# A change to a kernel

A Trainium2 kernel in Tile for eight cores. Each change is traced through the code before it is run; then its result is given, and at the end why.

## The inputs

From the reference program:

~~~python
D_MODEL = 1024
BATCH = 1
SEQ = 2048
DEPTH = 1
EXPAND = 2
D_MIX = EXPAND * D_MODEL
W_CONF = D_MIX // 2
W_HYENA = D_MIX - W_CONF
N_GROUPS_CONF = 8
N_GROUPS_HYENA = 8
CONF_KERNEL = 31
HYENA_ORDER = 2
HYENA_SHORT_KERNEL = 3
FILTER_EMB_DIM = 33
FILTER_ORDER = 64
FILTER_SIN_W = 1.0
DECAY_TARGET = 1e-2
FAST_DECAY_PCT = 0.3
SLOW_DECAY_PCT = 1.5
NORM_EPS = 1e-5
D_IN_PROJ = 3 * W_CONF + (HYENA_ORDER + 1) * W_HYENA + W_HYENA
SPLIT_IDX = [W_CONF, 2 * W_CONF, 3 * W_CONF, 3 * W_CONF + (HYENA_ORDER + 1) * W_HYENA]
kernel_name = "hybrid_conformer_hyena_block"
_first_inputs = setup_float32
_narrow_inputs = setup_float32
~~~

The reference program's inputs, by name, type and shape, before any split over the cores:

~~~text
x: bfloat16 [1, 2048, 1024]
norm_g: bfloat16 [1, 1024]
w_in: bfloat16 [1, 1024, 7168]
conf_dw_w: bfloat16 [1, 31, 1024]
conf_dw_b: bfloat16 [1, 1024]
conf_ln_g: bfloat16 [1, 1024]
conf_ln_b: bfloat16 [1, 1024]
hy_short_w: bfloat16 [1, 3, 3072]
hy_short_b: bfloat16 [1, 3072]
filt_w1: bfloat16 [1, 33, 64]
filt_b1: bfloat16 [1, 64]
filt_freq1: bfloat16 [1, 64]
filt_w2: bfloat16 [1, 64, 64]
filt_b2: bfloat16 [1, 64]
filt_freq2: bfloat16 [1, 64]
filt_w3: bfloat16 [1, 64, 64]
filt_b3: bfloat16 [1, 64]
filt_freq3: bfloat16 [1, 64]
filt_w_out: bfloat16 [1, 64, 2048]
hy_deltas: bfloat16 [1, 2, 1024]
hy_skip: bfloat16 [1, 1024]
hy_norm_g: bfloat16 [1, 1024]
w_out: bfloat16 [1, 2048, 1024]
final_g: bfloat16 [1024]
~~~

## The kernel

This version passes the check below.

~~~python
import numpy as np
import ml_dtypes
import concourse.bass as bass
from concourse import mybir
from concourse.libnrt import PhysicalAddress, get_dma_mask_from_physical, logical_to_physical_core_id
BF = mybir.dt.bfloat16
F32 = mybir.dt.float32
AL = mybir.AluOpType
AF = mybir.ActivationFunctionType
NPBF = ml_dtypes.bfloat16
EPS = 1e-5
WIN = 98
NWIN = 21
GROUPS = [list(range(8))]
def input_shard_spec():
    return {}
def _consts():
    b = np.arange(128)
    k1 = np.arange(128)
    th = 2 * np.pi * np.outer(b, k1) / 128
    th16 = 2 * np.pi * np.outer(b, 16 + 32 * k1) / 4096
    C, S, C16, S16 = np.cos(th), np.sin(th), np.cos(th16), np.sin(th16)
    dft = np.stack([C, S, -S, C16, -S16, C16.T, -S16.T], axis=1)
    F1 = np.zeros((128, 16, 2, 128))
    Fi = np.zeros((128, 16, 2, 128))
    a = np.arange(16)
    for g in range(16):
        for bl in range(8):
            for j in range(16):
                ph = 2 * np.pi * ((8 * g + bl) * j / 4096 + a * j / 32)
                F1[bl * 16 + a, g, 0, bl * 16 + j] = np.cos(ph)
                Fi[bl * 16 + j, g, 0, bl * 16 + a] = np.cos(ph) * (1 if j == 0 else 2) / 4096
                if j == 0:
                    F1[bl * 16 + a, g, 1, bl * 16] = (-1.0) ** a
                    Fi[bl * 16, g, 1, bl * 16 + a] = (-1.0) ** a / 4096
                else:
                    F1[bl * 16 + a, g, 1, bl * 16 + j] = -np.sin(ph)
                    Fi[bl * 16 + j, g, 1, bl * 16 + a] = -2 * np.sin(ph) / 4096
    n = np.arange(128)
    kre, kim = np.arange(65), np.arange(1, 64)
    D1 = np.concatenate([np.cos(2 * np.pi * np.outer(n, kre) / 128), -np.sin(2 * np.pi * np.outer(n, kim) / 128)], 1)
    D2 = np.concatenate([-np.sin(2 * np.pi * np.outer(n, kre) / 128), np.cos(2 * np.pi * np.outer(n, kim) / 128)], 1)
    D2[:, 0] = 0
    D2[:, 64] = 0
    ere = np.where((kre == 0) | (kre == 64), 1.0, 2.0)
    i = np.arange(WIN)
    DI = np.concatenate([ere[:, None] * np.cos(2 * np.pi * np.outer(kre, i) / 128), -2 * np.sin(2 * np.pi * np.outer(kim, i) / 128)], 0) * (0.5 / 128)
    jt = np.arange(31)
    GA = np.concatenate([np.cos(2 * np.pi * np.outer(jt, kre) / 128), np.cos(2 * np.pi * np.outer(jt, kim) / 128)], 1)
    GB = np.concatenate([-np.sin(2 * np.pi * np.outer(jt, kre) / 128), np.sin(2 * np.pi * np.outer(jt, kim) / 128)], 1)
    L = 2048
    q = np.arange(128)
    order = np.concatenate([128 * (q % 16) + 8 * g + q // 16 for g in range(16)])
    t = np.linspace(0.0, 1.0, L).astype(np.float32)
    w = (2.0 * np.pi / L) * np.arange(L)
    f = np.linspace(1e-4, 15, 16)
    z = np.concatenate([t[:, None], np.cos(w[:, None] * f), -np.sin(w[:, None] * f)], 1)
    zT = z[order].T.astype(np.float32)
    tn = -t[order].astype(np.float64)
    parts, rest = [], tn
    for _ in range(3):
        p = rest.astype(NPBF)
        parts.append(p)
        rest = rest - p.astype(np.float64)
    tn3 = np.stack(parts)
    eye = np.eye(128)
    center = eye - 1 / 128
    ones = np.full((128, 128), 1 / 128)
    cst = np.concatenate([dft.reshape(128, -1), D1, D2, DI, eye, center, ones], 1)
    return dict(
        F1=F1.reshape(128, -1).astype(NPBF), Fi=Fi.reshape(128, -1).astype(NPBF), cst=cst.astype(NPBF),
        GAB=np.concatenate([GA, GB], 1).astype(NPBF), zT=zT, tn3=tn3.astype(NPBF),
    )
def kernel(tc, ins, outs):
    nc = tc.nc
    out = outs[0]
    cn = {k: nc.inline_tensor(np.ascontiguousarray(v), name="cn_" + k) for k, v in _consts().items()}
    pid = nc.partition_id()
    def ch(n=128):
        return bass.ds(pid * n, n)
    with (
        tc.sbuf_pool(name="cp", bufs=1) as cp,
        tc.sbuf_pool(name="wk", bufs=2) as wk,
        tc.psum_pool(name="pm", bufs=4) as pm,
        tc.psum_pool(name="pf", bufs=4) as pf,
        tc.tile_pool(name="dr", bufs=1, space=bass.MemoryType.DRAM) as dr,
    ):
        def mmt(name="mm"):
            return pm.tile([128, 512], F32, name="mm", tag="mm")
        def fft_t():
            return pf.tile([128, 512], F32, name="ft", tag="ft")
        P0, P1 = "natural_log_exp_and_others", "silu_and_others"
        ph_state = dict(pre=None, ins=[])
        def after(x, y, sync=False):
            cls = mybir.DependencyClass.Sync if sync else mybir.DependencyClass.NoSync
            tc.add_manual_dep(x.ins, y.ins.name, mybir.DependencyInfo(cls, mybir.DependencyReason.DATA), reason="order")
        def act_phase(name):
            p = nc.scalar.preload_act_table_set(name)
            for i in ph_state["ins"]:
                after(p, i)
            if ph_state["pre"] is not None:
                after(p, ph_state["pre"])
            ph_state["pre"], ph_state["ins"] = p, []
        def act(*args, **kw):
            i = nc.scalar.activation(*args, **kw)
            after(i, ph_state["pre"])
            ph_state["ins"].append(i)
            return i
        ngb = cp.tile([128, 1024], BF, name="ngb")
        nc.scalar.dma_start(out=ngb[:], in_=ins["norm_g"][0:1, :].broadcast_to([128, 1024]))
        tn3 = cp.tile([3, 2048], BF, name="tn3")
        nc.scalar.dma_start(out=tn3[:], in_=cn["tn3"][:, :])
        adl_b = cp.tile([3, 2, 128], BF, name="adl_b")
        nc.gpsimd.dma_start(out=adl_b[:], in_=ins["hy_deltas"][:, :, ch()].broadcast_to([3, 2, 128]))
        x_t = [cp.tile([128, 1024], BF, name=f"x{i}") for i in range(2)]
        for i in range(2):
            nc.sync.dma_start(out=x_t[i][:], in_=ins["x"][0, bass.ds(pid * 128 + 1024 * i, 128), :])
        NC1 = 7 * 128 + 256 + WIN
        cst = cp.tile([128, NC1 + 384], BF, name="cst")
        nc.sync.dma_start(out=cst[:, NC1:], in_=cn["cst"][:, NC1:])
        dft = cst[:, 0:896].rearrange("p (m k) -> p m k", m=7)
        D1, D2 = cst[:, 896:1024], cst[:, 1024:1152]
        DI = cst[:, 1152:1152 + WIN]
        ident, center, ones = (cst[:, NC1 + 128 * m:NC1 + 128 * m + 128] for m in range(3))
        epst = cp.tile([128, 1], F32, name="epst")
        nc.vector.memset(epst[:], EPS)
        zf = cp.tile([33, 256], F32, name="zf")
        nc.sync.dma_start(out=zf[:], in_=cn["zT"][:, bass.ds(pid * 256, 256)])
        fw_b = cp.tile([64, 192], BF, name="fw_b")
        nc.gpsimd.memset(fw_b[:, 0:64], 0.0)
        fp_b = cp.tile([64, 6], BF, name="fp_b")
        wall = cp.tile([128, 7, 8, 128], BF, name="wall")
        names = ["val", "gate", "cz", "x0", "x1", "v", "hz"]
        def load_w(nm, eng=nc.sync):
            s = names.index(nm)
            return eng.dma_start(
                out=wall[:, s],
                in_=ins["w_in"][0, :, bass.ds(pid * 128 + 1024 * s, 128)].rearrange("(k p) c -> p k c", p=128),
            )
        for l in range(3):
            eng = nc.gpsimd if l == 0 else nc.sync
            nc.sync.dma_start(out=fw_b[0:33 if l == 0 else 64, 64 * l:64 * l + 64], in_=ins[f"filt_w{l + 1}"][0])
            eng.dma_start(out=fp_b[:, l:l + 1], in_=ins[f"filt_b{l + 1}"][0].unsqueeze(1))
            eng.dma_start(out=fp_b[:, 3 + l:4 + l], in_=ins[f"filt_freq{l + 1}"][0].unsqueeze(1))
        load_w("v", nc.gpsimd)
        load_w("x1", nc.gpsimd)
        pb = cp.tile([128, 16], BF, name="pb")
        nc.sync.dma_start(out=pb[:, 0:9], in_=ins["hy_short_w"][0].rearrange("j (s c) -> j s c", s=3)[:, :, ch()].rearrange("j s c -> c (j s)"))
        nc.sync.dma_start(out=pb[:, 9:12], in_=ins["hy_short_b"][0].rearrange("(s c) -> s c", s=3)[:, ch()].rearrange("s c -> c s"))
        for i, nm in enumerate(["conf_dw_b", "conf_ln_g", "conf_ln_b", "hy_norm_g"]):
            nc.sync.dma_start(out=pb[:, 12 + i:13 + i], in_=ins[nm][0, ch()].unsqueeze(1))
        ORDER = tc.manual_schedule(engines={mybir.EngineType.PE})
        ORDER.__enter__()
        uT = [[cp.tile([128, 4, 128], BF, name=f"uT{i}{kh}") for kh in range(2)] for i in range(2)]
        ss = [cp.tile([128, 1], F32, name=f"ss{i}") for i in range(2)]
        adl = cp.tile([3, 256], BF, name="adl")
        dc = cp.tile([128, 8, 512], F32, name="dc", tag="big")
        def row_scale(i, behind):
            junk = wk.tile([128, 1024], BF, name="junk", tag="ln")
            q = nc.scalar.activation(junk[:], x_t[i][:], AF.Square, accum_out=ss[i][:])
            if behind is not None:
                after(q, behind)
            act(ss[i][:], ss[i][:], AF.Ln, scale=1.0 / 1024, bias=epst[:])
            return act(ss[i][:], ss[i][:], AF.Exp, scale=-0.5)
        def row_t(i):
            for kh in range(2):
                u = wk.tile([128, 512], BF, name="un")
                sl = slice(512 * kh, 512 * kh + 512)
                nc.vector.scalar_tensor_tensor(u[:], x_t[i][:, sl], ss[i][:], ngb[:, sl], AL.mult, AL.mult)
                pt = pf.tile([128, 512], BF, name="ftb", tag="ft")
                for k in range(4):
                    nc.tensor.transpose(pt[:, 128 * k:128 * k + 128], u[:, 128 * k:128 * k + 128], ident)
                last = nc.vector.tensor_copy(uT[i][kh][:].rearrange("p k t -> p (k t)"), pt[:])
            return last
        act_phase(P0)
        first = row_scale(0, None)
        after(act(adl[:], adl_b[:].rearrange("p s c -> p (s c)"), AF.Abs), first)
        row_scale(1, first)
        row_t(0)
        def decay(lo, hi):
            for gg in range(lo, hi):
                pe = mmt()
                for e in range(2):
                    g = 2 * gg + e
                    nc.tensor.matmul(pe[:, 256 * e:256 * e + 256], lhsT=tn3[:, 128 * g:128 * g + 128], rhs=adl[:], start=True, stop=True)
                act(dc[:, gg], pe[:], AF.Exp)
        decay(0, 4)
        ut_last = row_t(1)
        decay(4, 8)
        act_phase(P1)
        MAG = 1.5 * 2.0 ** 23
        h3 = cp.tile([64, 256], BF, name="h3")
        prev = [zf]
        def mlp(l):
            fw = wk.tile([64, 64], F32, name="fw", bufs=1)
            after(nc.vector.tensor_copy(fw[:], fw_b[:, 64 * l:64 * l + 64]), ut_last)
            fpl = wk.tile([64, 2], F32, name="fpl")
            after(nc.vector.tensor_copy(fpl[:, 0:1], fp_b[:, l:l + 1]), ut_last)
            after(nc.vector.tensor_scalar(fpl[:, 1:2], fp_b[:, 3 + l:4 + l], 1.0 / (2 * np.pi), None, AL.mult), ut_last)
            ps = fft_t()
            kk = 33 if l == 0 else 64
            nc.tensor.matmul(ps[:64, :256], lhsT=fw[:kk, :], rhs=prev[0][:], start=True, stop=True)
            u = wk.tile([64, 256], F32, name="mu", tag="xb")
            nc.vector.tensor_scalar(u[:], ps[:64, :256], fpl[:, 0:1], fpl[:, 1:2], AL.add, AL.mult)
            km = wk.tile([64, 256], F32, name="mk", tag="sq")
            nc.vector.tensor_scalar(km[:], u[:], MAG, None, AL.add)
            r = wk.tile([64, 256], F32, name="mr", tag="rs")
            nc.vector.scalar_tensor_tensor(r[:], km[:], MAG, u[:], AL.subtract, AL.subtract)
            prev[0] = h3 if l == 2 else wk.tile([64, 256], F32, name="mh", tag="sa")
            return act(prev[0][:], r[:], AF.Sin, scale=-6.283185)
        mlp(0)
        mlp(1)
        pr = cp.tile([128, 16], F32, name="pr")
        wout = [None, None]
        def load_wout(i, behind, sync=False):
            for h in range(2):
                o = 1024 * i + 512 * h
                d = nc.sync.dma_start(out=wout[i][h][:], in_=ins["w_out"][0, o:o + 512, :].rearrange("(k p) n -> p k n", p=128))
                after(d, behind, sync)
        def gated(dma, t):
            after(dma, t, sync=True)
            return dma
        def sw(j, s):
            return pr[:, 3 * j + s:3 * j + s + 1]
        def proj_k(ps, s, i, hh, ks):
            for k in ks:
                nc.tensor.matmul(
                    ps[:], lhsT=wall[:, s, k, :],
                    rhs=ua[i][k // 4][:, 4 * hh:4 * hh + 4, k % 4, :], start=(k == 0), stop=(k == 7),
                )
        cnt = [0]
        def evac(dst, src, pat="av"):
            cnt[0] += 1
            if pat[cnt[0] % len(pat)] == "a":
                return nc.scalar.activation(dst, src, AF.Copy)
            return nc.vector.tensor_copy(dst, src)
        class Short:
            def __init__(self, nm, s3, tg):
                self.s, self.s3 = names.index(nm), s3
                self.p = cp.tile([128, 2050], BF, name="p_" + nm, tag="p_" + tg)
                self.h = cp.tile([128, 2048], BF, name="h_" + nm, tag="h_" + tg)
                nc.gpsimd.memset(self.p[:, 0:1], 0.0)
                nc.gpsimd.memset(self.p[:, 2049:2050], 0.0)
            def evac(self, c, ps):
                nc.scalar.activation(self.p[:, 1 + 512 * c:513 + 512 * c], ps[:], AF.Copy)
                nc.scalar.activation(self.h[:, 512 * c:512 * c + 512], ps[:], AF.Identity, scale=sw(1, self.s3), bias=pr[:, 9 + self.s3:10 + self.s3])
            def conv(self, half):
                sl = slice(0, 1023) if half == 0 else slice(1023, 2048)
                p, h = self.p, self.h
                nc.vector.scalar_tensor_tensor(h[:, sl], p[:, sl], sw(0, self.s3), h[:, sl], AL.mult, AL.add)
                nc.vector.scalar_tensor_tensor(h[:, sl], p[:, sl.start + 2:sl.stop + 2], sw(2, self.s3), h[:, sl], AL.mult, AL.add)
        h3a = cp.tile([64, 8, 256], BF, name="h3a", tag="mixc")
        ua = [[cp.tile([128, 8, 4, 128], BF, name=f"ua{i}{kh}") for kh in range(2)] for i in range(2)]
        trig = {}
        sv, sx1 = Short("v", 2, "v"), Short("x1", 1, "x1")
        def vx1(i):
            tiles = [(q, c, mmt()) for q in (sv, sx1) for c in range(2)]
            for kh in range(2):
                for q, c, ps in tiles:
                    proj_k(ps, q.s, i, c, range(4 * kh, 4 * kh + 4))
                    yield
            for q, c, ps in tiles:
                q.evac(2 * i + c, ps)
            for q in (sv, sx1):
                q.conv(i)
        def run(gen, n=99):
            for _ in range(n):
                if next(gen, "end") == "end":
                    return
        with tc.collective(replica_groups=GROUPS, shared_outs=[h3a[:]] + [ua[i][kh][:] for i in range(2) for kh in range(2)], sems=5) as cc:
            incs = []
            for i in range(2):
                for kh in range(2):
                    incs.append(cc.remote_dma_broadcast_einops(ua[i][kh][:], uT[i][kh][:], remote_sem=cc.sems[2 * i + kh], repeat="R p k t -> S p R k t"))
                    trig[i, kh] = cc.last_trigger
            for i in range(2):
                for kh in range(2):
                    cc.wait_inc(cc.sems[2 * i + kh], incs[2 * i + kh], acquire=[ua[i][kh][:]])
            g0 = vx1(0)
            run(g0, 2)
            h3_last = mlp(2)
            after(nc.vector.tensor_copy(pr[:], pb[:]), ut_last)
            ih = cc.remote_dma_broadcast_einops(h3a[:], h3[:], remote_sem=cc.sems[4], repeat="R p a -> S p R a")
            cc.wait_inc(cc.sems[4], ih, acquire=[h3a[:]])
        run(g0)
        wfo = cp.tile([64, 2, 128], BF, name="wfo")
        gated(nc.sync.dma_start(out=wfo[:], in_=ins["filt_w_out"][0].rearrange("f (s c) -> f s c", s=2)[:, :, ch()]), trig[0, 0])
        skip = cp.tile([1, 128], BF, name="skip")
        gated(nc.sync.dma_start(out=skip[:], in_=ins["hy_skip"][0:1, ch()]), trig[0, 0])
        F1 = cp.tile([128, 16, 2, 128], BF, name="F1")
        gated(nc.sync.dma_start(out=F1[:], in_=cn["F1"][:, :].rearrange("p (g r m) -> p g r m", g=16, r=2)), trig[1, 0])
        for nm in ["val", "gate"]:
            gated(load_w(nm), trig[1, 0])
        cD = dr.tile([15 + 2048 + 25, 128], BF, name="cD")
        zr = cp.tile([25, 128], BF, name="zr")
        nc.gpsimd.memset(zr[:], 0.0)
        gated(nc.sync.dma_start(out=cD[0:15, :], in_=zr[0:15, :]), trig[1, 1])
        gated(nc.sync.dma_start(out=cD[2063:2088, :], in_=zr[:]), trig[1, 1])
        gated(nc.sync.dma_start(out=cst[:, :NC1], in_=cn["cst"][:, :NC1]), trig[1, 0])
        cw = cp.tile([31, 128], BF, name="cw")
        gated(nc.sync.dma_start(out=cw[:], in_=ins["conf_dw_w"][0, :, ch()]), trig[1, 1])
        gab = cp.tile([31, 256], BF, name="gab")
        gated(nc.sync.dma_start(out=gab[:], in_=cn["GAB"][:, :]), trig[1, 1])
        for nm in ["x0", "cz", "hz"]:
            gated(load_w(nm), trig[1, 1])
        sd = cp.tile([128, 16, 2, 128], BF, name="sd")
        def filt(gg):
            ph = fft_t()
            for e in range(2):
                g = 2 * gg + e
                nc.tensor.matmul(ph[:, 256 * e:256 * e + 256], lhsT=h3a[:, g // 2, 128 * (g % 2):128 * (g % 2) + 128],
                                 rhs=wfo[:].rearrange("f s c -> f (s c)"), start=True, stop=True)
            hd = wk.tile([128, 2, 2, 128], BF, name="hd")
            nc.vector.tensor_tensor(hd[:].rearrange("p a s c -> p (a s c)"), ph[:], dc[:, gg], AL.mult)
            nc.gpsimd.tensor_tensor(sd[:, 2 * gg:2 * gg + 2, 0, :], hd[:, :, 0, :], hd[:, :, 1, :], AL.add)
            nc.vector.tensor_tensor(sd[:, 2 * gg:2 * gg + 2, 1, :], hd[:, :, 0, :], hd[:, :, 1, :], AL.subtract)
            if gg == 0:
                nc.vector.tensor_tensor(sd[0:1, 0, 0, :], sd[0:1, 0, 0, :], skip[:], AL.add)
        g1 = vx1(1)
        run(g1, 2)
        for gg in range(8):
            filt(gg)
            run(g1, 1)
        run(g1)
        z = cp.tile([128, 2048], BF, name="z")
        zo = z[:].rearrange("p (n a) -> p a n", a=16)
        hvv, hxv = (q.h[:].rearrange("p (a n) -> p a n", a=16) for q in (sv, sx1))
        nc.vector.tensor_tensor(zo[:, 0:7], hvv[:, 0:7], hxv[:, 0:7], AL.mult)
        nc.vector.tensor_tensor(zo[:, 7:16], hvv[:, 7:16], hxv[:, 7:16], AL.mult)
        aT = cp.tile([128, 16, 128], BF, name="aT", tag="p_v")
        def valgate(m):
            ps = mmt()
            i = m // 4
            for e in range(2):
                R = 2 * (m % 4) + e
                for k in range(8):
                    nc.tensor.matmul(ps[:, 256 * e:256 * e + 256], lhsT=ua[i][k // 4][:, R, k % 4, :], rhs=wall[:, 0:2, k, :], start=(k == 0), stop=(k == 7))
                if e == 0:
                    yield
            pv = ps[:].rearrange("p (e s c) -> p e s c", e=2, s=2)
            th = wk.tile([128, 2, 128], BF, name="th")
            act(th[:], pv[:, :, 1, :], AF.Tanh, scale=0.5)
            nc.vector.scalar_tensor_tensor(aT[:, 2 * m:2 * m + 2, :], th[:], 1.0, pv[:, :, 0, :], AL.add, AL.mult)
            if m % 4 == 3:
                nc.gpsimd.dma_start(out=cD[15 + 1024 * i:15 + 1024 * i + 1024, :].rearrange("(e p) c -> p e c", p=128), in_=aT[:, 8 * i:8 * i + 8])
            yield
        def vg_all():
            for m in range(8):
                yield from valgate(m)
        vg = vg_all()
        fA3 = cp.tile([128, 16, 2, 256], BF, name="fA3", tag="big")
        fD = dr.tile([16, 128, 2, 256], BF, name="fD")
        fas = [None, None]
        def kstage(g):
            gh, g8 = g // 8, g % 8
            if g8 == 0:
                fas[gh] = cp.tile([128, 8, 2, 256], BF, name=f"fa{gh}", tag=f"woc{gh}")
            fa = fas[gh]
            ps = fft_t()
            for r in range(2):
                nc.tensor.matmul(ps[:, 256 * r:256 * r + 256], lhsT=F1[:, g, r, :], rhs=sd[:, g].rearrange("p s c -> p (s c)"), start=True, stop=True)
            evac(fa[:, g8].rearrange("p r c -> p (r c)"), ps[:], "a")
            if g8 % 4 == 3:
                nc.sync.dma_start(out=fD[g - 3:g + 1].rearrange("g p r c -> p g (r c)"), in_=fa[:, g8 - 3:g8 + 1].rearrange("p g r c -> p g (r c)"))
        run(vg, 2)
        for g in range(16):
            kstage(g)
            if g % 2:
                run(vg, 1)
        for gh in range(2):
            nc.sync.dma_start(out=fA3[64 * gh:64 * gh + 64].rearrange("p j r c -> p (j r c)"), in_=fD[8 * gh:8 * gh + 8].rearrange("g (b j) r c -> (g b) (j r c)", b=8))
        zT = cp.tile([128, 16, 128], BF, name="zT")
        zv = z[:].rearrange("p (g m) -> p g m", g=16)
        for gg in range(2):
            pt = pf.tile([128, 1024], BF, name="ftb", tag="ft")
            for e in range(8):
                nc.tensor.transpose(pt[:, 128 * e:128 * e + 128], zv[:, 8 * gg + e], ident)
            nc.vector.tensor_copy(zT[:, 8 * gg:8 * gg + 8, :].rearrange("p g c -> p (g c)"), pt[:])
            run(vg, 1)
        A2 = cp.tile([128, 16, 2, 128], BF, name="A2", tag="sd")
        A3 = cp.tile([128, 16, 2, 128], BF, name="A3")
        aD = dr.tile([16, 128, 2, 128], BF, name="aD")
        for g2 in range(8):
            ps = fft_t()
            for e in range(4):
                g = 2 * g2 + e // 2
                nc.tensor.matmul(ps[:, 128 * e:128 * e + 128], lhsT=F1[:, g, e % 2, :], rhs=zT[:, g, :], start=True, stop=True)
            evac(A2[:, 2 * g2:2 * g2 + 2].rearrange("p g r c -> p (g r c)"), ps[:], "av")
            if g2 % 4 == 3:
                q0 = 2 * g2 - 6
                nc.sync.dma_start(out=aD[q0:q0 + 8].rearrange("g p r c -> p g (r c)"), in_=A2[:, q0:q0 + 8].rearrange("p g r c -> p g (r c)"))
            if g2 % 4 == 3:
                run(vg, 1)
        for gh in range(2):
            a3_load = nc.sync.dma_start(out=A3[64 * gh:64 * gh + 64].rearrange("p j r c -> p (j r c)"), in_=aD[8 * gh:8 * gh + 8].rearrange("g (b j) r c -> (g b) (j r c)", b=8))
        run(vg)
        aw = cp.tile([128, NWIN, 128], BF, name="aw")
        for w0, w1 in ((0, 10), (10, NWIN)):
            base = cD[WIN * w0:WIN * w0 + 128, :]
            src = bass.AP(tensor=base.tensor, offset=base.offset, ap=[[128, 128], [128 * WIN, w1 - w0], [1, 128]])
            aw_load = nc.gpsimd.dma_start(out=aw[:, w0:w1], in_=src)
        Fi = cp.tile([128, 16, 2, 128], BF, name="Fi", tag="F1")
        after(nc.sync.dma_start(out=Fi[:], in_=cn["Fi"][:, :].rearrange("p (g r m) -> p g r m", g=16, r=2)), a3_load)
        fgb = cp.tile([128, 1024], BF, name="fgb", tag="ngb")
        after(nc.sync.dma_start(out=fgb[:], in_=ins["final_g"][:].unsqueeze(0).broadcast_to([128, 1024])), a3_load)
        x_r = [cp.tile([128, 1024], BF, name=f"xr{i}", tag=f"x{i}") for i in range(2)]
        for i in range(2):
            for e in range(2):
                after(nc.sync.dma_start(out=x_r[i][64 * e:64 * e + 64], in_=ins["x"][0, bass.ds(pid * 256 + (128 * e + 64 * i), 64), :]), a3_load)
        wout[0] = [cp.tile([128, 4, 1024], BF, name=f"wout0{h}", tag=f"woc{h}") for h in range(2)]
        load_wout(0, aw_load, sync=True)
        sx0 = Short("x0", 0, "v")
        s_cz = cp.tile([128, 2048], BF, name="s_cz", tag="zT")
        ghz = cp.tile([128, 2048], BF, name="s_hz", tag="tn3")
        def proj(nm, c):
            ps = mmt()
            for kh in range(2):
                proj_k(ps, names.index(nm), c // 2, c % 2, range(4 * kh, 4 * kh + 4))
                if kh == 0:
                    yield
            if nm == "x0":
                sx0.evac(c, ps)
                if c % 2:
                    sx0.conv(c // 2)
            elif nm == "cz":
                act(s_cz[:, 512 * c:512 * c + 512], ps[:], AF.Silu)
            else:
                evac(ghz[:].rearrange("p (n a) -> p a n", a=16)[:, 4 * c:4 * c + 4], ps[:].rearrange("p (a n) -> p a n", a=4), "a")
            yield
        def fillers():
            for nm in ("x0", "cz", "hz"):
                for c in range(4):
                    yield from proj(nm, c)
        fl = fillers()
        C, S, nS, C16, nS16, C16T, nS16T = (dft[:, m, :] for m in range(7))
        Kr = cp.tile([128, 17, 128], BF, name="Kr")
        Ki = cp.tile([128, 17, 128], BF, name="Ki")
        def spec_re(ps, A, j0, off, w):
            sl = slice(off, off + w)
            lo = 1 if j0 == 0 else 0
            nc.tensor.matmul(ps[:], lhsT=C, rhs=A[:, j0:j0 + 4, 0, sl], start=True, stop=False)
            nc.tensor.matmul(ps[:, lo * 128:], lhsT=S, rhs=A[:, j0 + lo:j0 + 4, 1, sl], start=False, stop=True)
        def spec_im(ps, A, j0, off, w):
            sl = slice(off, off + w)
            lo = 1 if j0 == 0 else 0
            nc.tensor.matmul(ps[:], lhsT=nS, rhs=A[:, j0:j0 + 4, 0, sl], start=True, stop=False)
            nc.tensor.matmul(ps[:, lo * 128:], lhsT=C, rhs=A[:, j0 + lo:j0 + 4, 1, sl], start=False, stop=True)
        run(fl, 0)
        for j0 in (4, 8, 12, 0):
            ps = fft_t()
            spec_re(ps, fA3, j0, 0, 128)
            evac(Kr[:, j0:j0 + 4, :].rearrange("p j c -> p (j c)"), ps[:])
            ps = fft_t()
            spec_im(ps, fA3, j0, 128, 128)
            evac(Ki[:, j0:j0 + 4, :].rearrange("p j c -> p (j c)"), ps[:])
        ps = fft_t()
        nc.tensor.matmul(ps[:, 0:128], lhsT=C16, rhs=fA3[:, 0, 1, 0:128], start=True, stop=True)
        nc.tensor.matmul(ps[:, 128:256], lhsT=nS16, rhs=fA3[:, 0, 1, 128:256], start=True, stop=True)
        evac(Kr[:, 16, :], ps[:, 0:128])
        evac(Ki[:, 16, :], ps[:, 128:256])
        XY = cp.tile([128, 4, 17, 128], BF, name="XY", tag="big")
        Xr, Xi, Yr, Yi = (XY[:, m] for m in range(4))
        T12 = cp.tile([128, 2, 5, 128], BF, name="T12", tag="T12")
        def prod(sl):
            tt = nc.vector.tensor_tensor
            T1, T2 = T12[:, 0, :sl.stop - sl.start], T12[:, 1, :sl.stop - sl.start]
            tt(Yr[:, sl], Xr[:, sl], Kr[:, sl], AL.mult)
            tt(T1, Xi[:, sl], Ki[:, sl], AL.mult)
            tt(Yr[:, sl], Yr[:, sl], T1, AL.subtract)
            tt(Yi[:, sl], Xr[:, sl], Ki[:, sl], AL.mult)
            tt(T2, Xi[:, sl], Kr[:, sl], AL.mult)
            tt(Yi[:, sl], Yi[:, sl], T2, AL.add)
        B3 = cp.tile([128, 16, 2, 128], BF, name="B3", tag="A3")
        B2 = cp.tile([128, 16, 2, 128], BF, name="B2", tag="sd")
        bD = dr.tile([16, 128, 2, 128], BF, name="bD")
        def x_spec(j0):
            if j0 == 12:
                ps = fft_t()
                nc.tensor.matmul(ps[:, 0:128], lhsT=C16, rhs=A3[:, 0, 1, :], start=True, stop=True)
                nc.tensor.matmul(ps[:, 128:256], lhsT=nS16, rhs=A3[:, 0, 1, :], start=True, stop=True)
                evac(Xr[:, 16, :], ps[:, 0:128], "a")
                evac(Xi[:, 16, :], ps[:, 128:256], "a")
            ps = fft_t()
            spec_re(ps, A3, j0, 0, 128)
            evac(Xr[:, j0:j0 + 4, :].rearrange("p j c -> p (j c)"), ps[:], "a")
            ps = fft_t()
            spec_im(ps, A3, j0, 0, 128)
            evac(Xi[:, j0:j0 + 4, :].rearrange("p j c -> p (j c)"), ps[:], "a")
        def inv1(j0):
            lo = 1 if j0 == 0 else 0
            for h in range(2):
                j1 = j0 + 2 * h
                ps = fft_t()
                pv = ps[:].rearrange("p (j r c) -> p j r c", j=2, r=2)
                lh = lo if h == 0 else 0
                nc.tensor.matmul(pv[:, :, 0, :], lhsT=C, rhs=Yr[:, j1:j1 + 2], start=True, stop=False)
                nc.tensor.matmul(pv[:, :, 0, :], lhsT=nS, rhs=Yi[:, j1:j1 + 2], start=False, stop=True)
                if lh:
                    nc.tensor.matmul(pv[:, 0, 1, :], lhsT=C16T, rhs=Yr[:, 16], start=True, stop=False)
                    nc.tensor.matmul(pv[:, 0, 1, :], lhsT=nS16T, rhs=Yi[:, 16], start=False, stop=True)
                nc.tensor.matmul(pv[:, lh:, 1, :], lhsT=S, rhs=Yr[:, j1 + lh:j1 + 2], start=True, stop=False)
                nc.tensor.matmul(pv[:, lh:, 1, :], lhsT=C, rhs=Yi[:, j1 + lh:j1 + 2], start=False, stop=True)
                evac(B3[:, j1:j1 + 2].rearrange("p j r c -> p (j r c)"), ps[:], "a")
        run(fl, 4)
        order = [4, 8, 12, 0]
        for n in range(6):
            if n < 4:
                x_spec(order[n])
            if 1 <= n < 5:
                j0 = order[n - 1]
                prod(slice(12, 17) if j0 == 12 else slice(j0, j0 + 4))
            if n >= 2:
                inv1(order[n - 2])
            run(fl, 1)
        for gh in range(2):
            nc.sync.dma_start(out=bD[8 * gh:8 * gh + 8].rearrange("g (b j) r c -> (g b) (j r c)", b=8), in_=B3[64 * gh:64 * gh + 64].rearrange("p j r c -> p (j r c)"))
        for gh in range(2):
            b2_load = nc.sync.dma_start(out=B2[:, 8 * gh:8 * gh + 8].rearrange("p g r c -> p g (r c)"), in_=bD[8 * gh:8 * gh + 8].rearrange("g p r c -> p g (r c)"))
        wout1 = cp.tile([128, 8, 1024], BF, name="wout1", tag="big")
        wout[1] = [wout1[:, 4 * h:4 * h + 4] for h in range(2)]
        load_wout(1, b2_load)
        KA = cp.tile([128, 2, 128], BF, name="KA")
        ps = fft_t()
        nc.tensor.matmul(ps[:, 0:128], lhsT=gab[:, 0:128], rhs=cw[:], start=True, stop=True)
        nc.tensor.matmul(ps[:, 128:256], lhsT=gab[:, 128:256], rhs=cw[:], start=True, stop=True)
        evac(KA[:].rearrange("p s c -> p (s c)"), ps[:, 0:256], "a")
        YP = cp.tile([128, NWIN, 128], BF, name="YP", tag="p_x1")
        YQ = cp.tile([128, NWIN, 128], BF, name="YQ")
        for w0 in range(0, NWIN, 4):
            n = min(4, NWIN - w0)
            for (D, Y, kx) in ((D1, YP, 0), (D2, YQ, 1)):
                ps = fft_t()
                nc.tensor.matmul(ps[:, :128 * n], lhsT=D, rhs=aw[:, w0:w0 + n, :], start=True, stop=True)
                nc.vector.tensor_tensor(Y[:, w0:w0 + n, :], ps[:, :128 * n].rearrange("p (w c) -> p w c", w=n),
                                        KA[:, kx, :].unsqueeze(1).broadcast_to([128, n, 128]), AL.mult)
            run(fl, 1)
        mixc = cp.tile([128, 2048], BF, name="mixc", tag="mixc")
        yn = cp.tile([128, 2048], BF, name="yn")
        chunks = [(WIN * w0, min(WIN * min(5, NWIN - w0), 2048 - WIN * w0)) for w0 in range(0, NWIN, 5)]
        xbs, xcs, sqs = {}, {}, {}
        def conf_a(c):
            (t0, T), w0 = chunks[c], 5 * c
            ps = fft_t()
            for e in range(min(5, NWIN - w0)):
                W = min(WIN, T - WIN * e)
                nc.tensor.matmul(ps[:, WIN * e:WIN * e + W], lhsT=YP[:, w0 + e, :], rhs=DI[:, :W], start=True, stop=False)
                nc.tensor.matmul(ps[:, WIN * e:WIN * e + W], lhsT=YQ[:, w0 + e, :], rhs=DI[:, :W], start=False, stop=True)
            xbs[c] = wk.tile([128, 490], BF, name="xb")
            nc.scalar.activation(xbs[c][:, :T], ps[:, :T], AF.Identity, bias=pr[:, 12:13])
        def conf_b(c):
            t0, T = chunks[c]
            pc = fft_t()
            nc.tensor.matmul(pc[:, :T], lhsT=center, rhs=xbs[c][:, :T], start=True, stop=True)
            xcs[c] = yn[:, t0:t0 + T]
            nc.vector.tensor_copy(xcs[c], pc[:, :T])
            sqs[c] = wk.tile([128, 490], BF, name="sq")
            nc.vector.tensor_tensor(sqs[c][:, :T], xcs[c], xcs[c], AL.mult)
        def conf_c(c):
            t0, T = chunks[c]
            pv = fft_t()
            nc.tensor.matmul(pv[:, :T], lhsT=ones, rhs=sqs[c][:, :T], start=True, stop=True)
            ln = wk.tile([128, 490], F32, name="ln")
            act(ln[:, :T], pv[:, :T], AF.Ln, bias=epst[:])
            rs = wk.tile([128, 490], BF, name="rs")
            act(rs[:, :T], ln[:, :T], AF.Exp, scale=-0.5)
            nc.vector.tensor_tensor(xcs[c], xcs[c], rs[:, :T], AL.mult)
        act_phase(P0)
        for step in range(len(chunks) + 2):
            for off, fn in ((0, conf_a), (1, conf_b), (2, conf_c)):
                if 0 <= step - off < len(chunks):
                    fn(step - off)
            run(fl, 1)
        run(fl)
        hx0 = sx0.h
        act_phase(P1)
        mcv = mixc[:].rearrange("p (i a n) -> p a i n", i=2, a=16)
        for c in range(4):
            sl = slice(512 * c, 512 * c + 512)
            sa = wk.tile([128, 512], BF, name="sac", tag="sa")
            act(sa[:], yn[:, sl], AF.Silu, scale=pr[:, 13:14], bias=pr[:, 14:15])
            v = "p (a i n) -> p a i n"
            nc.vector.tensor_tensor(mcv[:, 4 * c:4 * c + 4], sa[:].rearrange(v, a=4, i=2), s_cz[:, sl].rearrange(v, a=4, i=2), AL.mult)
        act(ghz[:], ghz[:], AF.Silu)
        act_phase(P0)
        nc.vector.tensor_scalar(ghz[:], ghz[:], pr[:, 15:16], None, AL.mult)
        mca = [cp.tile([128, 8, 128], BF, name=f"mca{i}") for i in range(2)]
        mha_t = cp.tile([128, 2, 8, 128], BF, name="mha", tag="T12")
        mha = [mha_t[:, i] for i in range(2)]
        with tc.collective(replica_groups=GROUPS, shared_outs=[t[:] for t in mca], sems=2) as cc:
            for i in range(2):
                inc = cc.remote_dma_broadcast_einops(mca[i][:], mixc[:, 1024 * i:1024 * i + 1024], remote_sem=cc.sems[i], rearrange="R p (S t) -> S p R t")
                cc.wait_inc(cc.sems[i], inc, acquire=[mca[i][:]])
        mixh = cp.tile([128, 2048], BF, name="mixh", tag="h_x1")
        yx = cp.tile([128, 4, 32, 16], BF, name="yx", tag="z")
        x0v, gzv = hx0[:].rearrange("p (a n) -> p n a", a=16), ghz[:].rearrange("p (n a) -> p n a", a=16)
        mhv = mixh[:].rearrange("p (i a n) -> p i n a", i=2, a=16)
        gys, pvs = {}, {}
        def hy_a(q):
            ps = fft_t()
            for e in range(4):
                g = 4 * q + e
                for r in range(2):
                    nc.tensor.matmul(ps[:, 128 * e:128 * e + 128], lhsT=B2[:, g, r, :], rhs=Fi[:, g, r, :], start=(r == 0), stop=(r == 1))
            n = slice(32 * q, 32 * q + 32)
            nc.vector.tensor_tensor(yx[:, q], ps[:].rearrange("p (n a) -> p n a", a=16), x0v[:, n], AL.mult)
        def hy_s(q):
            n = slice(32 * q, 32 * q + 32)
            sq = wk.tile([128, 512], BF, name="sqh", tag="sq")
            nc.scalar.activation(sq[:], yx[:, q].rearrange("p n a -> p (n a)"), AF.Square)
            gys[q] = wk.tile([128, 32, 16], BF, name="gy", tag="sa")
            nc.vector.tensor_tensor(gys[q][:], yx[:, q], gzv[:, n], AL.mult)
            pvs[q] = fft_t()
            nc.tensor.matmul(pvs[q][:], lhsT=ones, rhs=sq[:], start=True, stop=True)
        def hy_b(q):
            ln = wk.tile([128, 512], F32, name="lnh", tag="ln")
            act(ln[:], pvs[q][:], AF.Ln, bias=epst[:])
            rs = wk.tile([128, 32, 16], BF, name="rsh", tag="rs")
            act(rs[:].rearrange("p n a -> p (n a)"), ln[:], AF.Exp, scale=-0.5)
            nc.vector.tensor_tensor(mhv[:, q // 2, 32 * (q % 2):32 * (q % 2) + 32], gys[q][:], rs[:], AL.mult)
        pso = []
        def out_mm(h, i, n):
            cols = slice(512 * n, 512 * n + 512)
            if h == 0:
                nc.tensor.matmul(pso[i][n][:], lhsT=ident, rhs=x_r[i][:, cols], start=True, stop=False)
            src = (mca, mha)[h][i]
            for k in range(8):
                nc.tensor.matmul(pso[i][n][:], lhsT=src[:, k, :], rhs=wout[h][k // 4][:, k % 4, cols], start=False, stop=(h + k == 8))
        pso += [[mmt() for n in range(2)] for i in range(2)]
        for q in range(6):
            if q < 4:
                hy_a(q)
            if 0 <= q - 1 < 4:
                hy_s(q - 1)
            if q - 2 >= 0:
                hy_b(q - 2)
        for i in range(2):
            for n in range(2):
                out_mm(0, i, n)
        with tc.collective(replica_groups=GROUPS, shared_outs=[mha_t[:]], sems=2) as cc:
            for i in range(2):
                inc = cc.remote_dma_broadcast_einops(mha[i], mixh[:, 1024 * i:1024 * i + 1024], remote_sem=cc.sems[i], rearrange="R p (S t) -> S p R t")
                cc.wait_inc(cc.sems[i], inc, acquire=[mha[i]])
        def halves(t, d, tag):
            return [[cp.tile([128] + d, BF, name=f"{t}{i}{n}", tag=f"{tag}{i}{n}") for n in range(2)] for i in range(2)]
        ob = halves("ob", [512], "uT")
        oa = halves("oa", [8, 512], "ua")
        hs = [cp.tile([128, 1024], F32, name=f"hs{i}", tag=["YQ", "p_x1"][i]) for i in range(2)]
        fs = cp.tile([128, 2, 2], F32, name="fs")
        fr = cp.tile([128, 2], F32, name="fr")
        for i in range(2):
            for n in range(2):
                out_mm(1, i, n)
        ORDER.__exit__(None, None, None)
        for i in range(2):
            for n in range(2):
                sl = slice(512 * n, 512 * n + 512)
                junk = wk.tile([128, 512], BF, name="junk", tag="ln")
                nc.scalar.activation(junk[:], pso[i][n][:], AF.Square, accum_out=fs[:, i, n:n + 1])
                nc.vector.tensor_tensor(hs[i][:, sl], pso[i][n][:], fgb[:, sl], AL.mult)
            nc.vector.tensor_tensor(fr[:, i:i + 1], fs[:, i, 0:1], fs[:, i, 1:2], AL.add)
            act(fr[:, i:i + 1], fr[:, i:i + 1], AF.Ln, scale=1.0 / 1024, bias=epst[:])
            act(fr[:, i:i + 1], fr[:, i:i + 1], AF.Exp, scale=-0.5)
            nc.vector.tensor_scalar(ob[i][0][:], hs[i][:, :512], fr[:, i:i + 1], None, AL.mult)
            nc.scalar.activation(ob[i][1][:], hs[i][:, 512:], AF.Copy, scale=fr[:, i:i + 1])
        with tc.collective(replica_groups=GROUPS, shared_outs=[oa[i][n][:] for i in range(2) for n in range(2)], sems=2) as cc:
            for i in range(2):
                for arm in tc.SwitchCoreId([mybir.EngineType.Pool], n=512):
                    me = arm.logical % 8
                    node = arm.node_id_4
                    to = PhysicalAddress.from_phys(logical_to_physical_core_id(arm.logical - me, node), node_id=node)
                    def engines(r):
                        src = logical_to_physical_core_id(arm.logical - me + r, node)
                        return get_dma_mask_from_physical(src, to.phys)
                    if me == 0:
                        cc.wait_entry_barrier(synchronizes=[oa[i][0][:], oa[i][1][:]])
                        total = sum(2 * bin(engines(r)).count("1") for r in range(1, 8))
                        cc.wait_inc(cc.sems[i], total, acquire=[oa[i][0][:], oa[i][1][:]])
                    else:
                        for n in range(2):
                            cc.remote_dma(oa[i][n][:, me, :], ob[i][n][:], remote_sem=cc.sems[i], pid=to.pnc, routing_id=to.rid, dma_engine_mask=engines(me))
        with tc.If(pid == 0):
            orow = out[0].rearrange("(r e i p) d -> i e p r d", r=8, e=2, i=2)
            for i in range(2):
                for n in range(2):
                    for e in range(2):
                        ov = orow[i, e, :, :, 512 * n:512 * n + 512]
                        sl = slice(64 * e, 64 * e + 64)
                        nc.sync.dma_start(out=ov[:, 1:8], in_=oa[i][n][sl, 1:8, :])
                        nc.gpsimd.dma_start(out=ov[:, 0], in_=ob[i][n][sl])
~~~

## The check

Each version is built for the chip and then run in the instruction-level simulator with its race detector on. The run must end, and the outputs must be finite and agree with the reference within bounds. A version can fail by a data race, a semaphore race, a deadlock, NaN or inf, wrong values, a read of memory that it has not written, or a refusal by the build. The simulator fills memory that was never written with NaN and refuses most reads of bytes that still belong to an earlier tile. Tile gives a tile its slot at its first write; tiles of one tag take their slots in the order in which the code first writes them, while other ready work may be reordered; a deadlock over slots is found when the kernel is built. The race detector takes semaphore waits and drains, with what follows from them, as order. Queue order serves between TensorE's matmuls and transposes, except in the row-tile case below; on another engine it does not order a compute instruction's write after an earlier compute instruction's read, whatever the distance. It also counts as data races, when nothing orders them, two engines on one PSUM bank and 32-partition quadrant, reads included; two matmuls from different row tiles of one tiling mode into one bank and quadrant; and two Pool instructions in which different Q7 cores both read or both write the same 16 partitions, the cores being counted from each operand's start partition. A wait on an engine's compute instruction covers its earlier compute instructions. Most reads of SBUF or PSUM bytes last written under another tensor's name are refused, padding included.

## Change 1, to the kernel above

~~~diff
--- before.py
+++ after.py
@@ -143,12 +143,6 @@
             eng.dma_start(out=fp_b[:, l:l + 1], in_=ins[f"filt_b{l + 1}"][0].unsqueeze(1))
             eng.dma_start(out=fp_b[:, 3 + l:4 + l], in_=ins[f"filt_freq{l + 1}"][0].unsqueeze(1))
         load_w("v", nc.gpsimd)
-        load_w("x1", nc.gpsimd)
-        pb = cp.tile([128, 16], BF, name="pb")
-        nc.sync.dma_start(out=pb[:, 0:9], in_=ins["hy_short_w"][0].rearrange("j (s c) -> j s c", s=3)[:, :, ch()].rearrange("j s c -> c (j s)"))
-        nc.sync.dma_start(out=pb[:, 9:12], in_=ins["hy_short_b"][0].rearrange("(s c) -> s c", s=3)[:, ch()].rearrange("s c -> c s"))
-        for i, nm in enumerate(["conf_dw_b", "conf_ln_g", "conf_ln_b", "hy_norm_g"]):
-            nc.sync.dma_start(out=pb[:, 12 + i:13 + i], in_=ins[nm][0, ch()].unsqueeze(1))
         ORDER = tc.manual_schedule(engines={mybir.EngineType.PE})
         ORDER.__enter__()
         uT = [[cp.tile([128, 4, 128], BF, name=f"uT{i}{kh}") for kh in range(2)] for i in range(2)]
@@ -205,9 +199,10 @@
             km = wk.tile([64, 256], F32, name="mk", tag="sq")
             nc.vector.tensor_scalar(km[:], u[:], MAG, None, AL.add)
             r = wk.tile([64, 256], F32, name="mr", tag="rs")
-            nc.vector.scalar_tensor_tensor(r[:], km[:], MAG, u[:], AL.subtract, AL.subtract)
+            rr = nc.vector.scalar_tensor_tensor(r[:], km[:], MAG, u[:], AL.subtract, AL.subtract)
             prev[0] = h3 if l == 2 else wk.tile([64, 256], F32, name="mh", tag="sa")
-            return act(prev[0][:], r[:], AF.Sin, scale=-6.283185)
+            act(prev[0][:], r[:], AF.Sin, scale=-6.283185)
+            return rr
         mlp(0)
         mlp(1)
         pr = cp.tile([128, 16], F32, name="pr")
@@ -247,8 +242,11 @@
             def conv(self, half):
                 sl = slice(0, 1023) if half == 0 else slice(1023, 2048)
                 p, h = self.p, self.h
-                nc.vector.scalar_tensor_tensor(h[:, sl], p[:, sl], sw(0, self.s3), h[:, sl], AL.mult, AL.add)
-                nc.vector.scalar_tensor_tensor(h[:, sl], p[:, sl.start + 2:sl.stop + 2], sw(2, self.s3), h[:, sl], AL.mult, AL.add)
+                n = sl.stop - sl.start
+                for j in (0, 2):
+                    tap = wk.tile([128, 1026], BF, name="tap", tag="ln")
+                    nc.vector.tensor_scalar(tap[:, :n], p[:, sl.start + j:sl.stop + j], sw(j, self.s3), None, AL.mult)
+                    nc.vector.tensor_tensor(h[:, sl], h[:, sl], tap[:, :n], AL.add)
         h3a = cp.tile([64, 8, 256], BF, name="h3a", tag="mixc")
         ua = [[cp.tile([128, 8, 4, 128], BF, name=f"ua{i}{kh}") for kh in range(2)] for i in range(2)]
         trig = {}
@@ -261,8 +259,6 @@
                     yield
             for q, c, ps in tiles:
                 q.evac(2 * i + c, ps)
-            for q in (sv, sx1):
-                q.conv(i)
         def run(gen, n=99):
             for _ in range(n):
                 if next(gen, "end") == "end":
@@ -273,36 +269,44 @@
                 for kh in range(2):
                     incs.append(cc.remote_dma_broadcast_einops(ua[i][kh][:], uT[i][kh][:], remote_sem=cc.sems[2 * i + kh], repeat="R p k t -> S p R k t"))
                     trig[i, kh] = cc.last_trigger
+            gated(load_w("x1"), trig[0, 0])
+            pb = cp.tile([128, 16], BF, name="pb")
+            pbl = [nc.sync.dma_start(out=pb[:, 0:9], in_=ins["hy_short_w"][0].rearrange("j (s c) -> j s c", s=3)[:, :, ch()].rearrange("j s c -> c (j s)")),
+                   nc.sync.dma_start(out=pb[:, 9:12], in_=ins["hy_short_b"][0].rearrange("(s c) -> s c", s=3)[:, ch()].rearrange("s c -> c s"))]
+            pbl += [nc.sync.dma_start(out=pb[:, 12 + i:13 + i], in_=ins[nm][0, ch()].unsqueeze(1)) for i, nm in enumerate(["conf_dw_b", "conf_ln_g", "conf_ln_b", "hy_norm_g"])]
+            for d in pbl:
+                gated(d, trig[0, 1])
             for i in range(2):
                 for kh in range(2):
                     cc.wait_inc(cc.sems[2 * i + kh], incs[2 * i + kh], acquire=[ua[i][kh][:]])
             g0 = vx1(0)
             run(g0, 2)
             h3_last = mlp(2)
-            after(nc.vector.tensor_copy(pr[:], pb[:]), ut_last)
+            after(nc.vector.tensor_copy(pr[:], pb[:]), h3_last)
             ih = cc.remote_dma_broadcast_einops(h3a[:], h3[:], remote_sem=cc.sems[4], repeat="R p a -> S p R a")
+            trig["h"] = cc.last_trigger
             cc.wait_inc(cc.sems[4], ih, acquire=[h3a[:]])
         run(g0)
         wfo = cp.tile([64, 2, 128], BF, name="wfo")
-        gated(nc.sync.dma_start(out=wfo[:], in_=ins["filt_w_out"][0].rearrange("f (s c) -> f s c", s=2)[:, :, ch()]), trig[0, 0])
+        gated(nc.sync.dma_start(out=wfo[:], in_=ins["filt_w_out"][0].rearrange("f (s c) -> f s c", s=2)[:, :, ch()]), trig[1, 1])
         skip = cp.tile([1, 128], BF, name="skip")
-        gated(nc.sync.dma_start(out=skip[:], in_=ins["hy_skip"][0:1, ch()]), trig[0, 0])
+        gated(nc.sync.dma_start(out=skip[:], in_=ins["hy_skip"][0:1, ch()]), trig[1, 1])
         F1 = cp.tile([128, 16, 2, 128], BF, name="F1")
-        gated(nc.sync.dma_start(out=F1[:], in_=cn["F1"][:, :].rearrange("p (g r m) -> p g r m", g=16, r=2)), trig[1, 0])
+        gated(nc.sync.dma_start(out=F1[:], in_=cn["F1"][:, :].rearrange("p (g r m) -> p g r m", g=16, r=2)), trig["h"])
         for nm in ["val", "gate"]:
-            gated(load_w(nm), trig[1, 0])
+            gated(load_w(nm), trig["h"])
         cD = dr.tile([15 + 2048 + 25, 128], BF, name="cD")
         zr = cp.tile([25, 128], BF, name="zr")
         nc.gpsimd.memset(zr[:], 0.0)
-        gated(nc.sync.dma_start(out=cD[0:15, :], in_=zr[0:15, :]), trig[1, 1])
-        gated(nc.sync.dma_start(out=cD[2063:2088, :], in_=zr[:]), trig[1, 1])
-        gated(nc.sync.dma_start(out=cst[:, :NC1], in_=cn["cst"][:, :NC1]), trig[1, 0])
+        gated(nc.sync.dma_start(out=cD[0:15, :], in_=zr[0:15, :]), trig["h"])
+        gated(nc.sync.dma_start(out=cD[2063:2088, :], in_=zr[:]), trig["h"])
+        gated(nc.sync.dma_start(out=cst[:, :NC1], in_=cn["cst"][:, :NC1]), trig["h"])
         cw = cp.tile([31, 128], BF, name="cw")
-        gated(nc.sync.dma_start(out=cw[:], in_=ins["conf_dw_w"][0, :, ch()]), trig[1, 1])
+        gated(nc.sync.dma_start(out=cw[:], in_=ins["conf_dw_w"][0, :, ch()]), trig["h"])
         gab = cp.tile([31, 256], BF, name="gab")
-        gated(nc.sync.dma_start(out=gab[:], in_=cn["GAB"][:, :]), trig[1, 1])
+        gated(nc.sync.dma_start(out=gab[:], in_=cn["GAB"][:, :]), trig["h"])
         for nm in ["x0", "cz", "hz"]:
-            gated(load_w(nm), trig[1, 1])
+            gated(load_w(nm), trig["h"])
         sd = cp.tile([128, 16, 2, 128], BF, name="sd")
         def filt(gg):
             ph = fft_t()
@@ -322,11 +326,12 @@
             filt(gg)
             run(g1, 1)
         run(g1)
+        for i in range(2):
+            for q in (sv, sx1):
+                q.conv(i)
         z = cp.tile([128, 2048], BF, name="z")
-        zo = z[:].rearrange("p (n a) -> p a n", a=16)
-        hvv, hxv = (q.h[:].rearrange("p (a n) -> p a n", a=16) for q in (sv, sx1))
-        nc.vector.tensor_tensor(zo[:, 0:7], hvv[:, 0:7], hxv[:, 0:7], AL.mult)
-        nc.vector.tensor_tensor(zo[:, 7:16], hvv[:, 7:16], hxv[:, 7:16], AL.mult)
+        for sl in (slice(0, 1023), slice(1023, 2048)):
+            nc.vector.tensor_tensor(z[:, sl], sv.h[:, sl], sx1.h[:, sl], AL.mult)
         aT = cp.tile([128, 16, 128], BF, name="aT", tag="p_v")
         def valgate(m):
             ps = mmt()
@@ -370,7 +375,7 @@
         for gh in range(2):
             nc.sync.dma_start(out=fA3[64 * gh:64 * gh + 64].rearrange("p j r c -> p (j r c)"), in_=fD[8 * gh:8 * gh + 8].rearrange("g (b j) r c -> (g b) (j r c)", b=8))
         zT = cp.tile([128, 16, 128], BF, name="zT")
-        zv = z[:].rearrange("p (g m) -> p g m", g=16)
+        zv = z[:].rearrange("p (a g b) -> p g b a", a=16, g=16)
         for gg in range(2):
             pt = pf.tile([128, 1024], BF, name="ftb", tag="ft")
             for e in range(8):
@@ -428,7 +433,7 @@
                 evac(ghz[:].rearrange("p (n a) -> p a n", a=16)[:, 4 * c:4 * c + 4], ps[:].rearrange("p (a n) -> p a n", a=4), "a")
             yield
         def fillers():
-            for nm in ("x0", "cz", "hz"):
+            for nm in ("cz", "x0", "hz"):
                 for c in range(4):
                     yield from proj(nm, c)
         fl = fillers()
~~~

### Trace

1. The diff, in order.
 - The early `x1` weight load (Pool queue) and the six `pb` loads are removed from before `ORDER`.
 - `mlp` returns `rr`, the DVE subtract, instead of the Sin.
 - `Short.conv` becomes multiply into a new tile `tap` [128,1026] BF (pool `wk`, tag `ln`), then add into `h`.
 - `conv` leaves `vx1`.
 - Inside the first collective come the `x1` load (gated on `trig[0,0]`) and the `pb` loads (gated on `trig[0,1]`); the `pr` copy is placed after `h3_last`; `trig["h"]` is recorded.
 - Later loads move to gates `trig[1,1]` or `trig["h"]`.
 - Both `conv` calls follow `run(g1)`; `z` is written in natural time order; `zv` permutes instead.
 - Fillers run `cz`, `x0`, `hz`.

2. Who writes `wall[:, 5]`, slot `v`, and slot 4, `x1`, before they are read? `run(g0, 2)` takes the first two tuples of `tiles`: (sv, c=0) and (sv, c=1), kh=0. Both use slot 5, loaded by the kept `load_w("v", nc.gpsimd)`. The first `x1` matmul comes in `run(g0)` after the collective, later in the code than the new load, so the tracked dependency makes it wait.

3. Does `pb` get all its bytes under its name? Columns 0:9, 9:12 and four of 12..15 make 16. The copy `pr[:] <- pb[:]` follows all six loads in code. `pr` is first read in `Short.evac` (`sw(1, ...)`, `pr[:, 9+s3]`), which the generator reaches only on its fifth resumption, under `run(g0)`. That is after the copy. The edge to `h3_last` links two DVE instructions, `rr` and the copy, and `rr` comes earlier. Order and data agree. The list comprehension's `i` has its own scope.

4. Can the new gates close a cycle? `trig[0,0]` and `trig[0,1]` need `uT`, made from `x`, `ngb`, `ss` and `ident`, none behind a new gate. `trig["h"]` needs `h3`: the Sin of `mlp(2)`, its matmul, and the PE order before it, which ends with two `v` projections. Those need `ua[0][0]`, `ua[0][1]` is not yet used, and `wall` slot 5. Nothing there waits for `x1`, `pb`, `F1`, `val`, `cst[:, :NC1]` or the rest. `fw_b` and `fp_b` remain in the early loads. The remote arrival of `ua[0][0]` depends on peers sending, which precedes all of these. No loop appears. `filt` needs `wfo` and `skip` (gate `trig[1,1]`) and `h3a`, all reachable.

5. Sin and table phases: `act(prev[0][:], r[:], AF.Sin...)` still registers in `ph_state`; only the return value differs. `mlp(0)` and `mlp(1)` returns are unused.

6. The taps. Half 0: `n = 1023`, reads `p[:, 0:1023]` and `p[:, 2:1025]`. Half 1: `n = 1025`, reads `p[:, 1023:2048]` and `p[:, 1025:2050]`, the last column being the zero memset at 2049. The tile holds 1026. The add reads `tap[:, :n]`, exactly what was just written. `sw` is an F32 [128,1] scalar, legal for the DVE multiply; the add has two SBUF tensors at partition 0. Sum: `h = scale*p[t]+bias + w0*p[t-1] + w2*p[t+1]`, as earlier, with one extra BF rounding per tap. A small error.

7. Tag `ln` slots. Old maximum is 2048 bytes (`junk`, `lnh`); now 2052, padded to 2080, times 2 is +64 bytes. Is space close? The `cp` tags add to about 190,368 bytes: `ua` 32768, `big` 17408, `woc` 16384, `wall` 14336, `F1`/`sd`/`A3` 24576, and the remainder. `wk` was 4096 + 2048 + 256 + 64 + 5×2048 + 1024 = 17,728. Sum 208,096; the Trainium skill's SBUF page puts the usable amount at about 208 KiB = 212,992. With 64 more, 208,160 leaves about 4,700. `pb` merely moves. It fits.

8. Could the `ln` order deadlock? First writes go `junk`, `junk`, four taps for half 0 (two streams by two taps), four for half 1, then `x0` taps, then `ln` in `conf_c`. Filler yields: `cz` 1–8, `x0` 9–16, `hz` 17–24. Runs give 4, then 10 after six trips, then 16 after six window groups. So `x0` conv(1) is issued in the last window trip, before `conf_c`. Its PE work is earlier in the manual PE order, and its evacuations are plain `nc.scalar.activation`, not tied to a phase. Each tap is freed by the add that follows it. No cycle.

9. Moving `conv` later: `aT` takes tag `p_v` after `sv.p`, and its first write must wait for the `conv` reads; those need only evacuations of `vx1(0)` and `vx1(1)`, already earlier on PE. `valgate` is issued later. `sx0.h` takes `h_v` after `z` has read `sv.h`. Sound.

10. Is the `z` permutation right? Old: `z[n*16+a] = h[a*128+n]`, and group g held m = 16·bl + a for n = 8g+bl. New: `z[t]` natural, `"p (a g b) -> p g b a"` with b=8, so t = 128a+8g+b, and `zv[:, g]` enumerates b outer, a inner. Example g=1, b=2, a=3: t = 394; old n=10, a=3 gives h[394] at m=35 and new m = 2·16+3 = 35. Same. Last: g=15, b=7, a=15 gives t=2047, m=127. The two `z` slices 0:1023 and 1023:2048 cover all.

11. The transpose operand is now [128, 8, 16], steps 1 and 128 elements, all within a partition row of 2048; the output remains a contiguous [128,128] BF block of an eight-block, 2 KiB bank. Is a three-dimensional free pattern legal? The Trainium skill's SBUF page says dim 0 supplies partitions and later dims are element steps, in a 4-D layout, so the hardware form exists and the step fits 16 bits. Whether the builder's transpose asks for a two-dimensional shape is not printed. The output pairs stay aligned.

12. `cz` before `x0`: `s_cz` takes tag `zT` after the A2 matmuls, issued earlier on PE. All four Silu calls are in phase P1, before the `act_phase(P0)` of the conformer part. `hx0` and `s_cz` are read after `run(fl)`. The two-yield shape per projection and the four `mm` slots are unchanged.

13. Weighing: no certain fault on any schedule. The riskiest new access is the strided `zv[:, 8 * gg + e]` in the transpose, closed for values by the index match of step 10 and for hardware by the pattern rule; a shape check in the builder is the residual doubt. The forecast is a pass.

Verdict before the run: it passes the check (chance of passing: 78 in 100).

### Result

The version was refused by the build.

~~~text
AssertionError: matmul: the stationary operand (lhsT) lowers to [[2048, 128], [1, 8], [128, 16]], which must be a [K, M] pattern with exactly one free dimension (got 3 dims including the partition dim); slice or rearrange lhsT so its free dims merge (the compiler back end: "RHS AP can only have one free dimension")
~~~

## Trying a fix

The message refuses a stationary operand [[2048, 128], [1, 8], [128, 16]]: 128 partitions of row 2048, then 8 elements at step 1 and 16 at step 128. That is `zv[:, 8 * gg + e]`, the data operand of `nc.tensor.transpose`, after the change made `zv` from `"p (a g b) -> p g b a"`. Steps 1 and 128 cannot merge into one free dimension. Step 11 left this open; step 13 forecast a pass. Group g needs t = 128a + 8g + b at position 16b + a, so with `z` in time order either nesting keeps two free dimensions. The repair can permute before the transpose. The multiply that writes `z` can do so through `zo` with no extra tile or copy, so `zv[:, g]` becomes 128 adjacent elements. Only the natural-order `z` lines and `zv` are undone.

~~~diff
--- before.py
+++ after.py
@@ -331,6 +331,8 @@
                 q.conv(i)
         z = cp.tile([128, 2048], BF, name="z")
-        for sl in (slice(0, 1023), slice(1023, 2048)):
-            nc.vector.tensor_tensor(z[:, sl], sv.h[:, sl], sx1.h[:, sl], AL.mult)
+        zo = z[:].rearrange("p (n a) -> p a n", a=16)
+        hvv, hxv = (q.h[:].rearrange("p (a n) -> p a n", a=16) for q in (sv, sx1))
+        nc.vector.tensor_tensor(zo[:, 0:7], hvv[:, 0:7], hxv[:, 0:7], AL.mult)
+        nc.vector.tensor_tensor(zo[:, 7:16], hvv[:, 7:16], hxv[:, 7:16], AL.mult)
         aT = cp.tile([128, 16, 128], BF, name="aT", tag="p_v")
         def valgate(m):
@@ -376,5 +378,5 @@
             nc.sync.dma_start(out=fA3[64 * gh:64 * gh + 64].rearrange("p j r c -> p (j r c)"), in_=fD[8 * gh:8 * gh + 8].rearrange("g (b j) r c -> (g b) (j r c)", b=8))
         zT = cp.tile([128, 16, 128], BF, name="zT")
-        zv = z[:].rearrange("p (a g b) -> p g b a", a=16, g=16)
+        zv = z[:].rearrange("p (g m) -> p g m", g=16)
         for gg in range(2):
             pt = pf.tile([128, 1024], BF, name="ftb", tag="ft")
~~~

Each transpose again reads [128, 128] with one free dimension of step 1, and the two multiplies cover all 16 blocks of 128, so the layout matches `F1`. No tile is added. What the refusal may have hidden stays as the remaining risk: the new gates inside the collective, the `tap` slots of tag `ln` with 64 more bytes, and the `cz` before `x0` order. The trace's checks of these hold on recount, so a pass is likely. Chance of passing: 83 in 100.

The patched version passed the check.

The run confirms that the refusal is gone and that nothing behind it fails the check; the patched version was not run on a chip. The patch cures the fault: the operand itself is contiguous again. It gives up the time-order `z` and its unit-step multiply, while the moved loads, the taps, the later `conv` and the `cz`-first order stay. Its two hunks were tested together.

## Why change 1 failed

The rule that decides is the one the message states: a stationary operand is [K, M] with exactly one free dimension. Two free dimensions, each of more than one element, merge only if the outer one's step equals the inner one's step times the inner one's count; here the outer step is 1, and the inner is 128 with a count of 16. Before the change the permutation was made by the vector engine's multiply through `zo`, so every slice that `nc.tensor.transpose` took from `zv` was one run of 128 elements.

On a chip. The build refuses this version, so no program exists and nothing reaches a chip.

The trace in hindsight. Step 11 failed. It reached the deciding operand, named its steps 1 and 128, and asked "Is a three-dimensional free pattern legal?" (there are two free dimensions). It then answered from the general 4-D operand layout: "so the hardware form exists". That layout does not settle what a stationary operand may be; the message does, with a narrower limit. Step 13 called the place "closed ... for hardware by the pattern rule" and kept the builder only as residual doubt.

The printed code gave a warning: every other `lhsT` and transposed slice is one contiguous run, such as `wall[:, s, k, :]`, `tn3[:, 128 * g:128 * g + 128]` and `u[:, 128 * k:128 * k + 128]`, and the earlier kernel used a strided multiply that kept `zv` so.

Step 3 miscounted: `vx1` yields eight times, four for each `kh`, before `q.evac`, so `pr` is first read on the ninth resumption and not the "fifth"; that is still under `run(g0)`, so its conclusion stands. Steps 4, 7 and 8, on the gates, the space and the `ln` slots, reach conclusions that the passing run of the patched version bears out. Step 10's index match holds, but values were never the issue.

To carry over. When a change moves a permutation from an elementwise write into the view fed to a TensorE transpose or `lhsT`, write out that operand's steps and counts and check that its free dimensions merge into one.
